# Rebalancing SBUF between the shared tile heap and the weight staging buffers, with a later load of the per-layer-embedding inputs and a reordered start

A Trainium2 kernel in Tile, reviewed for correctness before it was run.

## The reference

~~~python
import math
import jax, jax.numpy as jnp
from jax import lax
import numpy as np
D_MODEL = 1024
BATCH = 1
SEQ = 512
DEPTH = 1
PLE_DIM = 256
MOBA_HEADS = 8
MOBA_HEAD_DIM = D_MODEL // 16
MOBA_WIDTH = MOBA_HEADS * MOBA_HEAD_DIM
MOBA_BLOCK = 256
MOBA_TOPK = 3
MOBA_Q_CHUNK = 64
RET_HEADS = 4
RET_HEAD_DIM = D_MODEL // 8
RET_WIDTH = RET_HEADS * RET_HEAD_DIM
RET_CHUNK = 256
MIX_WIDTH = MOBA_WIDTH + RET_WIDTH
IN_PROJ_WIDTH = 3 * MOBA_WIDTH + 4 * RET_WIDTH
SEQ_PAD_MULTIPLE = 256
D_FF = 2816
CONV_WIDTH = 3
RMS_EPS = 1e-6
GN_EPS = 1e-5
kernel_name = "hymba_moba_retnet_convffn_ple"
def rmsnorm(x, g):
    xf = x.astype(jnp.float32)
    ms = jnp.mean(xf * xf, axis=-1, keepdims=True)
    return (xf * lax.rsqrt(ms + RMS_EPS)).astype(x.dtype) * g
def alibi_slopes(n_heads):
    return jnp.exp2(-8.0 * jnp.arange(1, n_heads + 1, dtype=jnp.float32) / n_heads)
def to_heads(t, n_heads, head_dim):
    b, s, _ = t.shape
    return t.reshape(b, s, n_heads, head_dim).transpose(0, 2, 1, 3)
def from_heads(t):
    b, h, s, d = t.shape
    return t.transpose(0, 2, 1, 3).reshape(b, s, h * d)
def moba_attention(q, k, v):
    B, H, S, Dh = q.shape
    nb = S // MOBA_BLOCK
    k_eff = min(MOBA_TOPK, nb)
    n_sel = k_eff * MOBA_BLOCK
    scale = Dh ** -0.5
    slopes = alibi_slopes(H)[:, None, None]
    kb = k.reshape(B, H, nb, MOBA_BLOCK, Dh)
    vb = v.reshape(B, H, nb, MOBA_BLOCK, Dh)
    kmean = jnp.mean(kb.astype(jnp.float32), axis=3).astype(k.dtype)
    kb_flat = kb.reshape(B * H * nb, MOBA_BLOCK, Dh)
    vb_flat = vb.reshape(B * H * nb, MOBA_BLOCK, Dh)
    head_base = (jnp.arange(B * H, dtype=jnp.int32) * nb).reshape(B, H, 1, 1)
    chunks_per_block = MOBA_BLOCK // MOBA_Q_CHUNK
    blk_pos = jnp.arange(MOBA_BLOCK, dtype=jnp.int32)
    blk_ids = jnp.arange(nb, dtype=jnp.int32)
    def one_chunk(c):
        start = c * MOBA_Q_CHUNK
        qc = lax.dynamic_slice_in_dim(q, start, MOBA_Q_CHUNK, axis=2)
        own = c // chunks_per_block
        q_pos = start + jnp.arange(MOBA_Q_CHUNK, dtype=jnp.int32)
        gate = jnp.einsum('bhqd,bhnd->bhqn', qc, kmean).astype(jnp.float32)
        gate = jnp.where(blk_ids < own, gate, -jnp.inf)
        gate_val, sel = lax.top_k(gate, k_eff)
        sel_valid = jnp.isfinite(gate_val)
        flat = head_base + sel
        k_sel = kb_flat[flat].reshape(B, H, MOBA_Q_CHUNK, n_sel, Dh)
        v_sel = vb_flat[flat].reshape(B, H, MOBA_Q_CHUNK, n_sel, Dh)
        s_sel = jnp.einsum('bhqd,bhqkd->bhqk', qc, k_sel).astype(jnp.float32) * scale
        key_pos_sel = (sel[..., None] * MOBA_BLOCK + blk_pos).reshape(B, H, MOBA_Q_CHUNK, n_sel)
        dist_sel = (q_pos[:, None] - key_pos_sel).astype(jnp.float32)
        s_sel = jnp.where(jnp.repeat(sel_valid, MOBA_BLOCK, axis=-1),
                          s_sel - slopes * dist_sel, -jnp.inf)
        k_own = lax.dynamic_index_in_dim(kb, own, axis=2, keepdims=False)
        v_own = lax.dynamic_index_in_dim(vb, own, axis=2, keepdims=False)
        s_own = jnp.einsum('bhqd,bhkd->bhqk', qc, k_own).astype(jnp.float32) * scale
        dist_own = q_pos[:, None] - (own * MOBA_BLOCK + blk_pos)[None, :]
        s_own = jnp.where(dist_own >= 0, s_own - slopes * dist_own.astype(jnp.float32), -jnp.inf)
        probs = jax.nn.softmax(jnp.concatenate([s_sel, s_own], axis=-1), axis=-1).astype(v.dtype)
        out = (jnp.einsum('bhqk,bhqkd->bhqd', probs[..., :n_sel], v_sel)
               + jnp.einsum('bhqk,bhkd->bhqd', probs[..., n_sel:], v_own))
        return out
    outs = lax.map(one_chunk, jnp.arange(S // MOBA_Q_CHUNK, dtype=jnp.int32))
    return jnp.moveaxis(outs, 0, 2).reshape(B, H, S, Dh)
def retention_chunkwise(q, k, v):
    B, H, S, Dh = q.shape
    C = RET_CHUNK
    nc = S // C
    gamma = 1.0 - jnp.exp2(-5.0 - jnp.arange(H, dtype=jnp.float32))
    log_g = jnp.log(gamma)
    idx = jnp.arange(C, dtype=jnp.float32)
    diff = idx[:, None] - idx[None, :]
    decay_intra = jnp.where(diff >= 0, jnp.exp(log_g[:, None, None] * jnp.maximum(diff, 0.0)), 0.0)
    q_decay = jnp.exp(log_g[:, None] * (idx + 1.0))[..., None]
    k_decay = jnp.exp(log_g[:, None] * (C - 1.0 - idx))[..., None]
    chunk_decay = jnp.exp(log_g * C)[:, None, None]
    k = k * (Dh ** -0.5)
    def chunks(t):
        return jnp.moveaxis(t.reshape(B, H, nc, C, Dh), 2, 0)
    def step(state, inp):
        qc, kc, vc = inp
        s = jnp.einsum('bhqd,bhkd->bhqk', qc, kc) * decay_intra
        inner = jnp.einsum('bhqk,bhkd->bhqd', s, vc)
        cross = jnp.einsum('bhqd,bhde->bhqe', qc * q_decay, state)
        new_state = chunk_decay * state + jnp.einsum('bhkd,bhke->bhde', kc * k_decay, vc)
        return new_state, inner + cross
    state0 = jnp.zeros((B, H, Dh, Dh), jnp.float32)
    _, outs = lax.scan(step, state0, (chunks(q), chunks(k), chunks(v)))
    return jnp.moveaxis(outs, 0, 2).reshape(B, H, S, Dh)
def head_groupnorm(o, g):
    mu = jnp.mean(o, axis=-1, keepdims=True)
    var = jnp.mean(jnp.square(o - mu), axis=-1, keepdims=True)
    return from_heads((o - mu) * lax.rsqrt(var + GN_EPS)) * g
def causal_dwconv(u, w, b):
    S = u.shape[1]
    up = jnp.pad(u, ((0, 0), (CONV_WIDTH - 1, 0), (0, 0)))
    out = b
    for j in range(CONV_WIDTH):
        out = out + w[j] * up[:, j:j + S]
    return out
def setup_inputs(seed: int = 0) -> dict:
    key = jax.random.key(seed)
    ks = jax.random.split(key, 17)
    f32 = jnp.float32
    def nrm(k, shape, scale):
        return jax.random.normal(k, shape, f32) * scale
    def gain(k, shape):
        return 1.0 + 0.02 * jax.random.normal(k, shape, f32)
    return {
        "x": nrm(ks[0], (BATCH, SEQ, D_MODEL), 1.0),
        "p": nrm(ks[1], (DEPTH, BATCH, SEQ, PLE_DIM), 1.0),
        "attn_norm": gain(ks[2], (DEPTH, D_MODEL)),
        "w_in": nrm(ks[3], (DEPTH, D_MODEL, IN_PROJ_WIDTH), D_MODEL ** -0.5),
        "ret_norm": gain(ks[4], (DEPTH, RET_WIDTH)),
        "w_out": nrm(ks[5], (DEPTH, MIX_WIDTH, D_MODEL), MIX_WIDTH ** -0.5),
        "ffn_norm": gain(ks[6], (DEPTH, D_MODEL)),
        "w_up": nrm(ks[7], (DEPTH, D_MODEL, D_FF), D_MODEL ** -0.5),
        "w_gate": nrm(ks[8], (DEPTH, D_MODEL, D_FF), D_MODEL ** -0.5),
        "conv_w": nrm(ks[9], (DEPTH, CONV_WIDTH, D_FF), CONV_WIDTH ** -0.5),
        "conv_b": nrm(ks[10], (DEPTH, D_FF), 0.01),
        "w_down": nrm(ks[11], (DEPTH, D_FF, D_MODEL), D_FF ** -0.5),
        "ple_norm": gain(ks[12], (DEPTH, D_MODEL)),
        "w_ple": nrm(ks[13], (DEPTH, PLE_DIM, D_MODEL), PLE_DIM ** -0.5),
        "w_ple_gate": nrm(ks[14], (DEPTH, D_MODEL, D_MODEL), D_MODEL ** -0.5),
        "final_norm": gain(ks[15], (D_MODEL,)),
    }
def reference(x, p, attn_norm, w_in, ret_norm, w_out, ffn_norm, w_up, w_gate, conv_w,
              conv_b, w_down, ple_norm, w_ple, w_ple_gate, final_norm):
    B, S, _ = x.shape
    S_pad = -(-S // SEQ_PAD_MULTIPLE) * SEQ_PAD_MULTIPLE
    split_points = [MOBA_WIDTH, 2 * MOBA_WIDTH, 3 * MOBA_WIDTH,
                    3 * MOBA_WIDTH + RET_WIDTH, 3 * MOBA_WIDTH + 2 * RET_WIDTH,
                    3 * MOBA_WIDTH + 3 * RET_WIDTH]
    for i in range(DEPTH):
        h = rmsnorm(x, attn_norm[i])
        proj = h @ w_in[i]
        proj = jnp.pad(proj, ((0, 0), (0, S_pad - S), (0, 0)))
        mq, mk, mv, rq, rk, rv, rg = jnp.split(proj, split_points, axis=-1)
        moba_out = from_heads(moba_attention(to_heads(mq, MOBA_HEADS, MOBA_HEAD_DIM),
                                             to_heads(mk, MOBA_HEADS, MOBA_HEAD_DIM),
                                             to_heads(mv, MOBA_HEADS, MOBA_HEAD_DIM)))
        ret = retention_chunkwise(to_heads(rq, RET_HEADS, RET_HEAD_DIM),
                                  to_heads(rk, RET_HEADS, RET_HEAD_DIM),
                                  to_heads(rv, RET_HEADS, RET_HEAD_DIM))
        ret_out = (head_groupnorm(ret, ret_norm[i]) * jax.nn.silu(rg)).astype(x.dtype)
        mix = jnp.concatenate([moba_out, ret_out], axis=-1)[:, :S]
        x = x + mix @ w_out[i]
        h = rmsnorm(x, ffn_norm[i])
        u = causal_dwconv(h @ w_up[i], conv_w[i], conv_b[i])
        x = x + (jax.nn.gelu(u) * (h @ w_gate[i])) @ w_down[i]
        g = jax.nn.sigmoid(rmsnorm(x, ple_norm[i]) @ w_ple_gate[i])
        x = x + (p[i] @ w_ple[i]) * g
    return rmsnorm(x, final_norm)
_drawn_inputs = setup_inputs
def setup_inputs(seed=0):
    import zlib
    import numpy as np
    out = dict(_drawn_inputs(seed))
    spreads = {}
    factors = {'attn_norm': 3.098,
     'ret_norm': 7.192,
     'ffn_norm': 10.718,
     'conv_b': 31.787,
     'ple_norm': 200.0,
     'final_norm': 23.374,
     'p': 6.569,
     'w_ple': 6.536,
     'w_ple_gate': 8.0}
    for name, (base, spread) in spreads.items():
        noise = np.random.default_rng([zlib.crc32(name.encode()), seed]).standard_normal(out[name].shape)
        drawn = base * np.exp(spread * noise) if base else spread * noise
        out[name] = __import__('jax').numpy.asarray(drawn.astype(out[name].dtype))
    for name, factor in factors.items():
        out[name] = (out[name] * factor).astype(out[name].dtype)
    return out
~~~

## The kernel before

This version passed the check below.

~~~python
from contextlib import ExitStack
import numpy as np
import concourse.bass as bass
import concourse.tile as tile
from concourse import mybir
from concourse.masks import make_identity
from concourse._compat import with_exitstack
F32 = mybir.dt.float32
F32R = mybir.dt.float32r
I32 = mybir.dt.int32
AF = mybir.ActivationFunctionType
ALU = mybir.AluOpType
AX = mybir.AxisListType
P = 128
T = 512
D = 1024
NT = T // P
ND = D // P
HM = 8
DH = 64
MW = HM * DH
HR = 4
DR = 128
RW = HR * DR
F = 2816
NF = F // P
PLE = 256
RMS_EPS = 1e-6
GN_EPS = 1e-5
NEG = -3.0e38
HEAP = 76
V_FFN, V_PLE, V_RET, V_CW, V_CB, V_ROWS = 0, 8, 16, 20, 86, 108
@with_exitstack
def hybrid_layer_kernel(ctx, tc, x, p, attn_norm, w_in, ret_norm, w_out, ffn_norm, w_up, w_gate,
                        conv_w, conv_b, w_down, ple_norm, w_ple, w_ple_gate, final_norm, decay, out):
    nc = tc.nc
    x, p, w_in, w_out, w_up, w_gate, w_down, w_ple, w_ple_gate = (
        x[0], p[0, 0], w_in[0], w_out[0], w_up[0], w_gate[0], w_down[0], w_ple[0], w_ple_gate[0])
    out = out[0]
    const = ctx.enter_context(tc.tile_pool(name="const", bufs=1))
    heap = ctx.enter_context(tc.tile_pool(name="heap", bufs=HEAP))
    wpool = ctx.enter_context(tc.tile_pool(name="wpool", bufs=1))
    small = ctx.enter_context(tc.tile_pool(name="small", bufs=4))
    psum = ctx.enter_context(tc.tile_pool(name="psum", bufs=8, space=bass.MemoryType.PSUM))
    n_of = {}
    def nm(s):
        n_of[s] = n_of.get(s, 0) + 1
        return f"{s}_{n_of[s]}"
    def h2k(s, dt=F32):
        return heap.tile([P, T], dt, tag="b2k", name=nm(s))
    def ps(s):
        return psum.tile([P, T], F32, tag="ps", name=nm(s))
    def sm(s, n=4, dt=F32):
        return small.tile([P, n], dt, tag=f"sm{n}", name=nm(s), bufs=12)
    def f(a):
        return a.bitcast(F32)
    def hi_of(src, s, scale=None):
        hi = h2k(s + "h", F32R)
        nc.scalar.activation(hi, src, AF.Copy, scale=1.0 if scale is None else scale)
        return hi
    def split(src, s):
        hi = hi_of(src, s)
        lo = h2k(s + "l", F32R)
        nc.vector.tensor_tensor(lo, src, f(hi), op=ALU.subtract)
        return hi, lo
    def split_scaled(src, g, s):
        hi = hi_of(src, s, scale=g)
        lo = h2k(s + "l", F32R)
        nc.vector.scalar_tensor_tensor(lo, src, g, f(hi), op0=ALU.mult, op1=ALU.subtract)
        return hi, lo
    def mm3(acc, a, b, first, last):
        nc.tensor.matmul(acc, a[0], b[0], start=first, stop=False)
        nc.tensor.matmul(acc, a[0], b[1], start=False, stop=False)
        nc.tensor.matmul(acc, a[1], b[0], start=False, stop=last)
    jobs, parts, ready, pindex = [], [], {}, {}
    def add_job(load, shape, keys, heaped=False):
        jobs.append([load, shape, None])
        for i, key in enumerate(keys):
            pindex[key] = len(parts)
            parts.append((key, len(jobs) - 1, i, heaped))
    def w_cols(keys, src, k0, nk, c0s, per=P):
        def load(raw):
            if all(b - a == per for a, b in zip(c0s, c0s[1:])):
                runs = [(0, len(c0s))]
            else:
                runs = [(j, 1) for j in range(len(c0s))]
            for j, n in runs:
                nc.sync.dma_start(raw[:, :, j * per:(j + n) * per],
                                  src[k0 * P:(k0 + nk) * P, c0s[j]:c0s[j] + n * per].rearrange("(k p) c -> p k c", p=P))
        add_job(load, (nk, len(c0s) * per, per), keys)
    def w_rows(keys, src, k0, c0, heaped=False):
        def load(raw):
            nc.sync.dma_start(raw, src[k0 * P:(k0 + 4) * P, c0:c0 + T].rearrange("(k p) c -> p k c", p=P))
        add_job(load, (4, T, 0), keys, heaped)
    issued, halved = [0], [0]
    def fetch(upto):
        while issued[0] < min(upto, len(jobs)):
            load, (nk, cols, _), _ = job = jobs[issued[0]]
            raw = wpool.tile([P, 2048], F32, tag="wr", name=nm("wr"), bufs=2)[:, :nk * cols]
            raw = raw.rearrange("p (k c) -> p k c", k=nk)
            load(raw)
            job[2] = raw
            issued[0] += 1
    def last_of(engine):
        return next(i for i in reversed(nc.cur_bb.bb.instructions) if i.engine == engine)
    def prepare(upto):
        while halved[0] < min(upto, len(parts)):
            key, j, i, heaped = parts[halved[0]]
            final = halved[0] + 1 == len(parts) or parts[halved[0] + 1][1] != j
            fetch(j + 2 if final else j + 1)
            (nk, cols, per), raw = jobs[j][1:]
            if heaped:
                ready[key] = split(raw[:, i, :], "wg")
            else:
                part = raw[:, :, i * per:(i + 1) * per] if per else raw[:, 2 * i:2 * i + 2, :]
                n, c = part.shape[1:]
                hi, lo = (wpool.tile([P, 1024], F32R, tag=tag, name=nm(tag), bufs=4)[:, :n * c].rearrange(
                    "p (k c) -> p k c", k=n) for tag in ("wh", "wl"))
                nc.scalar.activation(hi, part, AF.Copy)
                aside = key[0] in ("mv", "rq", "rk", "rg", "mq", "mk", "out") and key not in (("mv", 0), ("mv", 1))
                (nc.gpsimd if aside else nc.vector).tensor_tensor(lo, part, f(hi), op=ALU.subtract)
                ready[key] = (hi, lo)
            halved[0] += 1
    def need(key, ahead=1):
        prepare(pindex[key] + 1 + ahead)
        return ready.pop(key)
    QK = {"mq": 0, "mk": MW, "mv": 2 * MW, "rq": 3 * MW, "rk": 3 * MW + RW, "rv": 3 * MW + 2 * RW,
          "rg": 3 * MW + 3 * RW}
    for k in range(2):
        w_rows([("mv", 2 * k), ("mv", 2 * k + 1)], w_in, 4 * k, QK["mv"])
    feature_tiles = [(n, h) for h in range(HR) for n in ("rq", "rk", "rg")]
    feature_tiles += [(n, h) for h in range(HR) for n in ("mk", "mq")]
    for i in range(0, len(feature_tiles), 2):
        two = feature_tiles[i:i + 2]
        w_cols(two, w_in, 0, ND, [QK[n] + P * h for n, h in two])
        if i >= 16:
            w_cols([("out", 1, i // 2 - 8)], w_out, 4, 4, [256 * (i // 2 - 8)], 256)
    w_cols([("out", 1, 2), ("out", 1, 3)], w_out, 4, 4, [512, 768], 256)
    for g in range(2):
        w_cols([("out", 0, 2 * g), ("out", 0, 2 * g + 1)], w_out, 0, 4, [512 * g, 512 * g + 256], 256)
    HALVES = ((0, 12), (12, 10))
    for h, (f0, nf) in enumerate(HALVES):
        for ft in range(f0, f0 + nf, 2):
            w_cols([("up", ft), ("up", ft + 1)], w_up, 0, ND, [ft * P, (ft + 1) * P])
            w_cols([("gate", ft), ("gate", ft + 1)], w_gate, 0, ND, [ft * P, (ft + 1) * P])
        for g in range(4):
            for kc in range(2):
                if h == 1 and g >= 2 and kc == 1:
                    w_rows([("pg", 0, 4 * (g - 2) + j) for j in range(4)], w_ple_gate, 4 * (g - 2), 0, True)
                w_cols([("down", h, kc, 2 * g), ("down", h, kc, 2 * g + 1)], w_down, f0 + kc * nf // 2, nf // 2,
                       [256 * g, 256 * g + P])
    for k in range(2):
        w_rows([("pg", 1, 4 * k + j) for j in range(4)], w_ple_gate, 4 * k, T, True)
    ident = const.tile([P, P], F32, name="ident")
    make_identity(nc, ident)
    xn, vraw = [], []
    grow = const.tile([ND, P], F32, name="grow")
    nc.gpsimd.dma_start(grow, attn_norm[0].rearrange("(r c) -> r c", c=P))
    for k in range(ND):
        t = h2k("xn")
        nc.sync.dma_start(t.rearrange("p (t c) -> p t c", t=NT),
                          x[:, k * P:(k + 1) * P].rearrange("(t p) c -> p t c", p=P))
        xn.append(t)
        t = h2k("vraw")
        nc.sync.dma_start(t, w_in[k * P:(k + 1) * P, QK["rv"]:QK["rv"] + RW])
        vraw.append(t)
    ones = const.tile([P, 1], F32, name="ones")
    nc.vector.memset(ones, 1.0)
    blank = h2k("blank", F32R)
    nc.vector.memset(f(blank), 0.0)
    warm = ps("warm")
    for i in range(6):
        nc.tensor.matmul(warm, blank[:, :P], blank, start=True, stop=True)
    nc.scalar.activation(blank[:, :P], f(blank[:, :P]), AF.Copy)
    vrow = const.tile([V_ROWS, P], F32, name="vrow")
    for r, a in ((V_FFN, ffn_norm), (V_PLE, ple_norm), (V_RET, ret_norm)):
        v = a[0].rearrange("(r c) -> r c", c=P)
        nc.sync.dma_start(vrow[r:r + v.shape[0], :], v)
    nc.sync.dma_start(vrow[V_CW:V_CB, :], conv_w[0].rearrange("j (r c) -> (j r) c", c=P))
    nc.sync.dma_start(vrow[V_CB:V_ROWS, :], conv_b[0].rearrange("(r c) -> r c", c=P))
    fetch(2)
    gv_ps = ps("gv")
    nc.tensor.transpose(gv_ps[:, :ND], grow, ident[:ND, :ND])
    gv = const.tile([P, ND], F32, name="gv")
    nc.vector.tensor_copy(gv, gv_ps[:, :ND])
    def rsqrt(total, n, scale, eps, s):
        v = sm(s + "v", n)
        nc.vector.tensor_scalar(v, total, scale, eps, op0=ALU.mult, op1=ALU.add)
        return rsqrt_of(v, n, s)
    def rsqrt_of(v, n, s):
        sh = sm(s + "s", n, I32)
        nc.vector.tensor_scalar(sh, v.bitcast(I32), 1, None, op0=ALU.logical_shift_right)
        half = sm(s + "f", n)
        nc.vector.tensor_scalar(half, v, -0.5, None, op0=ALU.mult)
        y0 = sm(s + "y", n, I32)
        nc.vector.tensor_scalar(y0, sh, -1.0, float(0x5F3759DF), op0=ALU.mult, op1=ALU.add)
        y = y0.bitcast(F32)
        for i in range(3):
            t = sm(s + "t", n)
            if n == 1:
                nc.vector.scalar_tensor_tensor(t, y, half, y, op0=ALU.mult, op1=ALU.mult)
            else:
                nc.vector.tensor_tensor(t, y, y, op=ALU.mult)
                nc.vector.tensor_tensor(t, t, half, op=ALU.mult)
            y2 = sm(s + "y", n)
            nc.vector.scalar_tensor_tensor(y2, t, 1.5, y, op0=ALU.add, op1=ALU.mult)
            y = y2
        return y
    def row_of(y, s):
        r = ps(s)
        for t in range(NT):
            nc.tensor.transpose(r[:, t * P:(t + 1) * P], y[:, t:t + 1].to_broadcast([P, P]), ident)
        return r
    def column_sums(sq, s):
        r = ps(s)
        for t in range(NT):
            nc.tensor.matmul(r[:, t:t + 1], sq[:, t * P:(t + 1) * P], ones, start=True, stop=True)
        return r[:, :NT]
    xT, h1 = [], []
    ss = const.tile([P, ND, NT], F32, name="ss")
    def enter(k):
        tp = ps("xt")
        for t in range(NT):
            nc.tensor.transpose(tp[:, t * P:(t + 1) * P], xn[k][:, t * P:(t + 1) * P], ident)
        wh = hi_of(vraw[k], "rvw")
        g = gv[:, k:k + 1]
        hi = hi_of(tp, "h1", scale=g)
        r = h2k("xT")
        nc.scalar.activation(r, tp, AF.Copy)
        xT.append(r)
        wl, lo = h2k("rvwl", F32R), h2k("h1l", F32R)
        nc.vector.tensor_tensor(wl, vraw[k], f(wh), op=ALU.subtract)
        nc.vector.scalar_tensor_tensor(lo, tp, g, f(hi), op0=ALU.mult, op1=ALU.subtract)
        h1.append((hi, lo))
        return wh, wl
    def sum_squares(k):
        sq = h2k("sq")
        nc.gpsimd.tensor_tensor(sq, xn[k], xn[k], op=ALU.mult)
        nc.vector.tensor_reduce(ss[:, k, :], sq.rearrange("p (t c) -> p t c", t=NT), axis=AX.X, op=ALU.add)
    def token_tile(k, t):
        return h1[k][0][:, t * P:(t + 1) * P], h1[k][1][:, t * P:(t + 1) * P]
    rv_acc = [ps("rv") for _ in range(NT)]
    w_next = enter(0)
    for k in range(ND):
        w = w_next
        if k + 1 < ND:
            w_next = enter(k + 1)
        if k + 2 == ND:
            with tc.issue_after(last_of(mybir.EngineType.Activation)), tc.issue_after(last_of(mybir.EngineType.DVE)):
                prepare(2)
        for t in range(NT):
            mm3(rv_acc[t], token_tile(k, t), w, k == 0, k == ND - 1)
        sum_squares(k)
    tot = sm("tot")
    nc.vector.tensor_reduce(tot, ss.rearrange("p k t -> p t k"), axis=AX.X, op=ALU.add)
    r1 = const.tile([P, NT], F32, name="r1")
    nc.vector.tensor_copy(r1, rsqrt(tot, NT, 1.0 / D, RMS_EPS, "r1"))
    vec_ps = ps("vec")
    nc.tensor.transpose(vec_ps[:, :V_ROWS], vrow, ident[:V_ROWS, :V_ROWS])
    vec = const.tile([P, V_ROWS], F32, name="vec")
    nc.scalar.activation(vec, vec_ps[:, :V_ROWS], AF.Copy)
    def g_of(row):
        return vec[:, row:row + 1]
    base = h2k("base")
    nc.gpsimd.iota(base, pattern=[[1, T]], base=-384, channel_multiplier=-1, allow_small_or_imprecise_dtypes=True)
    nc.gpsimd.affine_select(base, base, pattern=[[-1, T]], base=384, channel_multiplier=1,
                            compare_op=ALU.is_ge, fill=NEG)
    mv_acc = []
    rv, mv = [], []
    for kk in range(4):
        w = need(("mv", kk))
        for t in range(NT):
            if kk == 0:
                mv_acc.append(ps("mv"))
            for k in (2 * kk, 2 * kk + 1):
                mm3(mv_acc[t], token_tile(k, t), (w[0][:, k % 2, :], w[1][:, k % 2, :]), k == 0, k == ND - 1)
        a = h2k("va")
        nc.scalar.activation(a, rv_acc[kk], AF.Copy, scale=r1[:, kk:kk + 1])
        mean = sm("vm")
        nc.vector.tensor_reduce(mean, a.rearrange("p (h e) -> p h e", h=HR), axis=AX.X, op=ALU.add)
        nc.vector.tensor_scalar(mean, mean, 1.0 / DR, None, op0=ALU.mult)
        c = h2k("vc")
        for h in range(HR):
            nc.vector.tensor_scalar(c[:, h * DR:(h + 1) * DR], a[:, h * DR:(h + 1) * DR], mean[:, h:h + 1], None,
                                    op0=ALU.subtract)
        rv.append(split(c, "rv"))
        if kk == 2:
            r1p = row_of(r1, "r1p")
            r1b = h2k("r1b")
            nc.scalar.activation(r1b, r1p, AF.Copy)
    mix = [None] * ND
    HALF = (slice(0, DH), slice(DH, 2 * DH))
    qs, sil = {}, {}
    def project(name, i):
        w = need((name, i))
        acc = ps("pj")
        for k in range(ND):
            mm3(acc, (w[0][:, k, :], w[1][:, k, :]), h1[k], k == 0, k == ND - 1)
        t = h2k("pt")
        nc.vector.scalar_tensor_tensor(t, acc, DH ** -0.5 if name == "mq" else 1.0, r1b, op0=ALU.mult, op1=ALU.mult)
        if name == "rg":
            sil[i] = h2k("sil")
            nc.scalar.activation(sil[i], t, AF.Silu)
        elif name == "mq":
            two = [h2k("mq2", F32R) for _ in range(2)]
            if i == 0:
                for e in range(2):
                    nc.scalar.activation(two[e][HALF[e]], t[HALF[e]], AF.Copy)
                    nc.vector.tensor_tensor(two[e][HALF[1 - e]], t[HALF[e]], f(two[e][HALF[e]]), op=ALU.subtract)
            both = split(t, "mq") if i else ()
            for e in range(2):
                for part, half in zip(both, HALF):
                    nc.sync.dma_start(f(two[e][half]), f(part[HALF[e]]))
            qs[name, i] = two
        elif name == "mk":
            both = split(t, "mk")
            two = [[h2k("mk2", F32R) for _ in range(2)] for _ in range(2)]
            for part, tiles in zip(both, two):
                for e in range(2):
                    for half in HALF:
                        nc.sync.dma_start(f(tiles[e][half]), f(part[HALF[e]]))
            qs[name, i] = two
        else:
            qs[name, i] = split(t, name)
    corner = []
    for i in range(3):
        corner.append([h2k("corner", F32R) for _ in range(2)])
        for t in corner[i]:
            nc.gpsimd.memset(f(t[:, 256:384] if i == 2 else t[:, :P]), 0.0)
    rs, rt, decs = {}, {}, {}
    def ret_decay(h):
        decs[h] = h2k("dec")
        nc.sync.dma_start(decs[h], decay[h])
    def ret_scores(h):
        q, k = qs.pop(("rq", h)), qs.pop(("rk", h))
        dec = decs.pop(h)
        if h + 1 < HR:
            ret_decay(h + 1)
        rs[h] = []
        for kt in range(NT):
            q0 = min(kt, 2) * P
            own = kt * P
            s = ps("rs")
            mm3(s[:, q0:], (k[0][:, own:own + P], k[1][:, own:own + P]), (q[0][:, q0:], q[1][:, q0:]), True, True)
            t = h2k("rt")
            nc.vector.tensor_tensor(t[:, own:], s[:, own:], dec[:, :T - own], op=ALU.mult)
            hi, lo = corner[2] if kt == NT - 1 else (h2k("rh", F32R), h2k("rl", F32R))
            nc.scalar.activation(hi[:, own:], t[:, own:], AF.Copy)
            nc.vector.tensor_tensor(lo[:, own:], t[:, own:], f(hi[:, own:]), op=ALU.subtract)
            rs[h].append((hi, lo))
    def ret_values(h):
        o = ps("ro")
        vc = slice(h * DR, (h + 1) * DR)
        for kt, (hi, lo) in enumerate(rs.pop(h)):
            q0 = min(kt, 2) * P
            mm3(o[:, q0:], (rv[kt][0][:, vc], rv[kt][1][:, vc]), (hi[:, q0:], lo[:, q0:]), kt == 0, kt == NT - 1)
        sq = h2k("rsq")
        nc.scalar.activation(sq, o, AF.Square)
        t1 = h2k("rt1")
        nc.vector.scalar_tensor_tensor(t1, o, g_of(V_RET + h), sil[h], op0=ALU.mult, op1=ALU.mult)
        rt[h] = sq, t1
    def ret_sums(h):
        sq, t1 = rt[h]
        rt[h] = rsqrt(column_sums(sq, "rcs"), NT, 1.0 / DR, GN_EPS, "rr"), t1
    def ret_gate(h):
        y, t1 = rt.pop(h)
        t2 = h2k("rt2")
        nc.vector.tensor_tensor(t2, row_of(y, "rrow"), t1, op=ALU.mult)
        mix[MW // P + h] = split(t2, "mx")
    biases, probs, probsT, pair = {}, {}, {}, {}
    def moba_bias(h):
        biases[h] = h2k("bias")
        nc.gpsimd.tensor_scalar(biases[h], base, 2.0 ** -(h + 1), None, op0=ALU.mult)
    def softmax(s, h, qt, e):
        keys = P * (qt + 1)
        least = sm("ml", 1)
        nc.vector.tensor_tensor_reduce(e, s[:, :keys], biases[h][:, T - keys:], scale=-1.0,
                                       scalar=3.4e38, op0=ALU.add, op1=ALU.min, accum_out=least)
        total = sm("mt", 1)
        nc.scalar.activation(e, e, AF.Exp, bias=least, scale=-1.0, accum_out=total)
        inv = sm("mi", 1)
        nc.vector.reciprocal(inv, total)
        nc.vector.tensor_scalar(e, e, inv, None, op0=ALU.mult)
    def moba_scores(g, b, step):
        q, (kh, kl) = qs["mq", g], qs["mk", g]
        if step == 0:
            probs[g, b] = {}
            if b == 0:
                pair[g] = [h2k("me") for _ in range(2)]
        pr, both = probs[g, b], pair[g]
        for qt in (2 * b + step,):
            keys = P * (qt + 1)
            wide = max(keys, 256)
            ss = [ps("ms") for _ in range(2)]
            own = slice(qt * P, (qt + 1) * P)
            for e in range(2):
                nc.tensor.matmul(ss[e][:, :wide], q[e][:, own], kh[e][:, :wide], start=True, stop=False)
                nc.tensor.matmul(ss[e][:, :wide], q[e][:, own], kl[e][:, :wide], start=False, stop=True)
            for e in range(2):
                if b == 0:
                    pr[e, qt] = both[e][:, qt * P:qt * P + keys]
                else:
                    pr[e, qt] = h2k("me")[:, :keys]
                softmax(ss[e], 2 * g + e, qt, pr[e, qt])
        if step == 0:
            return
        if b == 1:
            del qs["mq", g], qs["mk", g], pair[g]
            for e in range(2):
                del biases[2 * g + e]
        elif g + 1 < HM // 2:
            for e in range(2):
                moba_bias(2 * g + 2 + e)
    def moba_turn(g, b, e):
        pr = probs[g, b]
        if e == 0:
            probsT[g, b] = []
        if True:
            for kp in range(b, -1, -1):
                tp = ps("mp")
                hi, lo = corner[e] if kp == b else (h2k("mph", F32R), h2k("mpl", F32R))
                c0 = P if kp == b else 0
                for kt, c in ((2 * kp + 1, 0), (2 * kp, 256)):
                    for i in range(2):
                        qt = 2 * b + i
                        if kt <= qt:
                            nc.tensor.transpose(tp[:, c + i * P:c + (i + 1) * P], pr[e, qt][:, kt * P:(kt + 1) * P],
                                                ident)
                nc.scalar.activation(hi[:, c0:], tp[:, c0:], AF.Copy)
                nc.vector.tensor_tensor(lo[:, c0:], tp[:, c0:], f(hi[:, c0:]), op=ALU.subtract)
                probsT[g, b].append((e, kp, hi, lo))
    def moba_values(g, b):
        o = ps("mo")
        for e, kp, hi, lo in probsT.pop((g, b)):
            acc = o[:, e * 256:(e + 1) * 256]
            for kt, c in ((2 * kp + 1, 0), (2 * kp, 256)):
                v = mv[kt][g // 2][:, (2 * (g % 2) + e) * P:(2 * (g % 2) + e + 1) * P]
                nc.tensor.matmul(acc, v, hi[:, c:c + 256], start=kt == 2 * b + 1, stop=False)
                nc.tensor.matmul(acc, v, lo[:, c:c + 256], start=False, stop=kt == 0)
        if b == 0:
            mix[g] = (h2k("mxh", F32R), h2k("mxl", F32R))
        hi, lo = (m[:, b * 256:(b + 1) * 256] for m in mix[g])
        rest, t = h2k("mr"), h2k("mt")
        for e in range(2):
            acc = o[:, e * 256:(e + 1) * 256]
            nc.scalar.activation(rest[HALF[e], :256], acc[HALF[1 - e]], AF.Copy)
            nc.vector.tensor_tensor(t[HALF[e], :256], acc[HALF[e]], rest[HALF[e], :256], op=ALU.add)
        nc.scalar.activation(hi, t[:, :256], AF.Copy)
        nc.vector.tensor_tensor(lo, t[:, :256], f(hi), op=ALU.subtract)
    wout = {}
    def out_half(half, dt):
        if dt % 2 == 0:
            wout[half] = need(("out", half, dt // 2))
        w = wout[half]
        c = slice((dt % 2) * P, (dt % 2 + 1) * P)
        acc = ps("ou")
        for k in range(4):
            mm3(acc, (w[0][:, k, c], w[1][:, k, c]), mix[4 * half + k], k == 0, k == 3)
        return acc
    def out_two(dt, ks, accs=None):
        if accs is None:
            wout[dt] = need(("out", 0, dt // 2))
        accs = accs or [ps("ou") for _ in range(2)]
        for i in range(2):
            c = slice(i * P, (i + 1) * P)
            for k in ks:
                mm3(accs[i], (wout[dt][0][:, k, c], wout[dt][1][:, k, c]), mix[k], k == 0, k == 3)
        return accs
    def out_first(dt):
        acc = out_half(1, dt)
        t = h2k("x1p")
        nc.vector.tensor_tensor(t, acc, xT[dt], op=ALU.add)
        xT[dt] = t
    pT, wp, pw = [], {}, {}
    ple_in = {}
    def ple_load():
        for c in range(2):
            for k in range(2):
                t = ple_in["w", c, k] = h2k("wpr")
                nc.sync.dma_start(t, w_ple[k * P:(k + 1) * P, c * T:(c + 1) * T])
        for j in range(2):
            t = ple_in["p", j] = h2k("pn")
            nc.sync.dma_start(t.rearrange("p (t c) -> p t c", t=2),
                              p[j * 256:(j + 1) * 256, :].rearrange("(t p) c -> p t c", p=P))
    def ple_turn(j):
        tp = ps("pt")
        for t in range(NT):
            c = (t % 2) * PLE + j * P
            nc.tensor.transpose(tp[:, t * P:(t + 1) * P], ple_in["p", t // 2][:, c:c + P], ident)
        pT.append(split(tp, "pT"))
    def ple_weights(c, k):
        w = ple_in.pop(("w", c, k))
        hi = hi_of(w, "wp")
        lo = h2k("wpl", F32R)
        nc.gpsimd.tensor_tensor(lo, w, f(hi), op=ALU.subtract)
        wp[c, k] = hi, lo
    def ple_product(t, c):
        acc = ps("pw")
        for k in range(2):
            mm3(acc, (pT[k][0][:, t * P:(t + 1) * P], pT[k][1][:, t * P:(t + 1) * P]), wp[c, k], k == 0, k == 1)
        pw[t, c] = h2k("pw")
        nc.scalar.activation(pw[t, c], acc, AF.Copy)
    def moba_v(t):
        mv.append([h2k("mv", F32R) for _ in range(2)])
        for g in range(HM // 2):
            acc = mv_acc[t][:, g * P:(g + 1) * P].rearrange("p (e d) -> p e d", e=2)
            v = mv[t][g // 2][:, (g % 2) * 256:(g % 2 + 1) * 256].rearrange("p (s d) -> p s d", s=4)
            hi, lo = v[:, 0:4:3, :], v[:, 1:3, :]
            nc.scalar.activation(hi, acc, AF.Copy, scale=r1[:, t:t + 1])
            nc.vector.scalar_tensor_tensor(lo, acc, r1[:, t:t + 1], f(hi), op0=ALU.mult, op1=ALU.subtract)
    ret_decay(0)
    project("rq", 0)
    moba_v(0)
    project("rk", 0)
    moba_v(1)
    moba_v(2)
    project("rg", 0)
    tiles = feature_tiles[3:15]
    for h in range(HR):
        ret_scores(h)
        project(*tiles[3 * h])
        ret_values(h)
        if h == 0:
            moba_v(3)
        if h:
            ret_gate(h - 1)
        project(*tiles[3 * h + 1])
        ret_sums(h)
        project(*tiles[3 * h + 2])
        if h == 1:
            for e in range(2):
                moba_bias(e)
    ple_load()
    big = [lambda n=n, h=h: project(n, h) for n, h in feature_tiles[15:]]
    mid = [lambda dt=dt: out_first(dt) for dt in range(ND)]
    few = [lambda t=t, c=c: ple_product(t, c) for c in range(2) for t in range(NT)]
    fills = [[big[0]], [], []]
    for i in range(1, 5):
        fills += [[big[i]], mid[i - 1:i], []]
    fills += [[mid[4], few[0]], [mid[5]], [few[1]], [mid[6], few[2]], [mid[7]], [few[3]], [few[4]], [few[5]], [],
              [few[6]], [few[7]], [], [], [], []]
    out_accs = {}
    for i in range(HM + 2):
        for step in range(2):
            if i < HM:
                moba_scores(i // 2, i % 2, step)
            for go in fills[3 * i + step] if step == 0 else []:
                go()
        if i == 0:
            ret_gate(HR - 1)
        if i == HM + 1:
            out_accs[0] = out_two(0, range(3))
        if i >= 2:
            moba_values((i - 2) // 2, i % 2)
        for e in range(2):
            if 1 <= i <= HM:
                moba_turn((i - 1) // 2, (i - 1) % 2, e)
            for go in fills[3 * i + 1 + e]:
                go()
        if 1 <= i < 5:
            ple_weights((i - 1) // 2, (i - 1) % 2)
        if i in (2, 3):
            ple_turn(i - 2)
    out_accs[2] = out_two(2, range(3))
    for dt in range(0, 4, 2):
        out_two(dt, [3], out_accs[dt])
    def squares(t, sums):
        sq = h2k("sq")
        nc.scalar.activation(sq, t, AF.Square)
        if sums is None:
            return sq
        s2 = h2k("sqs")
        nc.vector.tensor_tensor(s2, sums, sq, op=ALU.add)
        return s2
    x1, h2, sums = [], [], None
    def next_norm(dt):
        h2.append(split_scaled(x1[dt], g_of(V_FFN + dt), "h2"))
    for dt in range(ND):
        acc = out_accs[dt // 2 * 2][dt % 2] if dt < 4 else out_half(0, dt)
        t = h2k("x1")
        nc.vector.tensor_tensor(t, acc, xT[dt], op=ALU.add)
        x1.append(t)
        if dt:
            next_norm(dt - 1)
    next_norm(ND - 1)
    for t in x1:
        sums = squares(t, sums)
    wup = {}
    def up_gate(name, ft, ks=range(ND), acc=None):
        if acc is None:
            acc = ps(name)
            wup[ft] = need((name, ft))
        w = wup[ft]
        for k in ks:
            mm3(acc, (w[0][:, k, :], w[1][:, k, :]), h2[k], k == 0, k == ND - 1)
        return acc
    def activate(ft, up, gate):
        u = wpool.tile([P, T + 2], F32, tag="u", name=nm("u"), bufs=2)
        nc.gpsimd.memset(u[:, 0:2], 0.0)
        nc.vector.tensor_tensor(u[:, 2:], up, r2b, op=ALU.mult)
        c = h2k("c")
        nc.scalar.activation(c, u[:, 2:], AF.Identity, scale=g_of(V_CW + 2 * NF + ft), bias=g_of(V_CB + ft))
        c1 = h2k("c1")
        nc.vector.scalar_tensor_tensor(c1, u[:, 1:T + 1], g_of(V_CW + NF + ft), c, op0=ALU.mult, op1=ALU.add)
        c2 = h2k("c2")
        nc.vector.scalar_tensor_tensor(c2, u[:, 0:T], g_of(V_CW + ft), c1, op0=ALU.mult, op1=ALU.add)
        ge = h2k("ge")
        nc.scalar.activation(ge, c2, AF.Gelu_apprx_tanh)
        ga = h2k("ga")
        nc.vector.tensor_tensor(ga, gate, r2b, op=ALU.mult)
        a = h2k("a")
        nc.vector.tensor_tensor(a, ge, ga, op=ALU.mult)
        return split(a, "ac")
    first_ups = [up_gate("up", i, range(ND - 1)) for i in range(2)]
    for i in range(2):
        up_gate("up", i, [ND - 1], first_ups[i])
    r2 = rsqrt(column_sums(sums, "cs2"), NT, 1.0 / D, RMS_EPS, "r2")
    first_gate = up_gate("gate", 0)
    r2p = row_of(r2, "r2p")
    r2b = h2k("r2b")
    nc.scalar.activation(r2b, r2p, AF.Copy)
    sums = None
    h3, x2 = [], x1
    for h, (f0, nf) in enumerate(HALVES):
        act = []
        for ft in range(f0, f0 + nf, 2):
            ups = first_ups if ft == 0 else [up_gate("up", ft + i) for i in range(2)]
            for i in range(2):
                act.append(activate(ft + i, ups[i], up_gate("gate", ft + i) if ft + i else first_gate))
        nk = nf // 2
        for g in range(4):
            accs = [ps("dn") for _ in range(2)]
            for kc in range(2):
                for i in range(2):
                    w = need(("down", h, kc, 2 * g + i))
                    for k in range(nk):
                        mm3(accs[i], (w[0][:, k, :], w[1][:, k, :]), act[kc * nk + k], kc == 0 and k == 0,
                            kc == 1 and k == nk - 1)
            for i in range(2):
                dt = 2 * g + i
                t = h2k("x2")
                nc.vector.tensor_tensor(t, accs[i], x1[dt], op=ALU.add)
                x1[dt] = t
            if h == 1:
                for i in range(2):
                    t = x1[2 * g + i]
                    h3.append(split_scaled(t, g_of(V_PLE + 2 * g + i), "h3"))
                    sums = squares(t, sums)
    fn = [h2k("fn") for _ in range(2)]
    with tc.issue_after(last_of(mybir.EngineType.SP)):
        for c in range(2):
            nc.sync.dma_start(fn[c], final_norm[None, c * T:(c + 1) * T].to_broadcast([P, T]))
    wg, x3, mean = {}, {}, {}
    def gate_product(t, c, lo, hi, acc=None, ks=range(ND)):
        acc = ps("pg") if acc is None else acc
        for k in ks:
            w = wg[c, k]
            mm3(acc[:, lo:hi], (h3[k][0][:, t * P:(t + 1) * P], h3[k][1][:, t * P:(t + 1) * P]),
                (w[0][:, lo:hi], w[1][:, lo:hi]), k == 0, k == ND - 1)
        return acc
    def x2_back(t, c):
        tp = ps("x2t")
        for i in range(4):
            nc.tensor.transpose(tp[:, i * P:(i + 1) * P], x2[4 * c + i][:, t * P:(t + 1) * P], ident)
        return tp
    def finish(t, c, accs, xt, cuts):
        s, m, sq = h2k("sg"), h2k("sm"), h2k("fsq")
        y = x3[t, c] = h2k("x3")
        cols = [slice(*cut) for cut in cuts]
        for acc, v in zip(accs, cols):
            nc.scalar.activation(s[:, v], acc[:, v], AF.Sigmoid, scale=r3[:, t:t + 1])
        for v in cols:
            nc.vector.tensor_tensor(m[:, v], s[:, v], pw[t, c][:, v], op=ALU.mult)
            nc.vector.tensor_tensor(y[:, v], m[:, v], xt[:, v], op=ALU.add)
            before, mean[t] = mean.get(t, RMS_EPS), sm("fm", 1)
            nc.vector.tensor_tensor_reduce(sq[:, v], y[:, v], y[:, v], scale=1.0 / D, scalar=before, op0=ALU.mult,
                                           op1=ALU.add, accum_out=mean[t])
        if len(cuts) == 1:
            yn = x3[t, c] = h2k("x3n")
            nc.gpsimd.tensor_tensor(yn, y, fn[c], op=ALU.mult)
    for k in range(ND):
        wg[0, k] = need(("pg", 0, k), 0)
    for c in range(2):
        for t in range(NT):
            if c == 0:
                for k in (2 * t, 2 * t + 1):
                    wg[1, k] = need(("pg", 1, k), 0)
            cuts = [(0, 256), (256, T)] if (t, c) == (NT - 1, 1) else [(0, T)]
            if (t, c) == (0, 0):
                early = [gate_product(i, 0, 0, T, None, range(ND - 1)) for i in range(2)]
                for i in range(2):
                    gate_product(i, 0, 0, T, early[i], [ND - 1])
                r3 = rsqrt(column_sums(sums, "cs3"), NT, 1.0 / D, RMS_EPS, "r3")
            last = (t, c) == (NT - 1, 1)
            xt = x2_back(t, c) if last else None
            if c == 0 and t < 2:
                accs = [early[t]]
            else:
                accs = [gate_product(t, c, *cut) for cut in cuts]
            xt = xt or x2_back(t, c)
            finish(t, c, accs, xt, cuts)
            if c == 0:
                continue
            o = [h2k("o") for _ in range(2)]
            r4 = rsqrt_of(mean[t], 1, "r4")
            if not last:
                for i in range(2):
                    nc.gpsimd.tensor_scalar(o[i], x3[t, i], r4, None, op0=ALU.mult)
            else:
                nc.scalar.activation(o[0], x3[t, 0], AF.Copy, scale=r4)
                for q in range(2):
                    v = slice(q * 256, (q + 1) * 256)
                    nc.vector.scalar_tensor_tensor(o[1][:, v], x3[t, 1][:, v], r4, fn[1][:, v],
                                                   op0=ALU.mult, op1=ALU.mult)
                    nc.sync.dma_start(out[t * P:(t + 1) * P, T + v.start:T + v.stop], o[1][:, v])
                nc.scalar.dma_start(out[t * P:(t + 1) * P, :T], o[0])
                break
            for i in range(2):
                nc.sync.dma_start(out[t * P:(t + 1) * P, i * T:(i + 1) * T], o[i])
    before = None
    for ins in list(nc.cur_bb.bb.instructions):
        if ins.engine != mybir.EngineType.PE:
            continue
        if before is not None:
            tc.add_manual_dep(ins, before.name, mybir.DependencyInfo(
                mybir.DependencyClass.NoSync, mybir.DependencyReason.DATA), reason="program order")
        before = ins
def decay_table():
    h = np.arange(HR, dtype=np.float64)
    lg = np.log1p(-np.exp2(-5.0 - h))
    d = np.arange(T)[None, :] - np.arange(P)[:, None]
    t = np.where(d >= 0, np.exp(lg[:, None, None] * np.maximum(d, 0)), 0.0) * DR ** -0.5
    return np.ascontiguousarray(t.astype(np.float32))
_INS = ["x", "p", "attn_norm", "w_in", "ret_norm", "w_out", "ffn_norm", "w_up", "w_gate", "conv_w", "conv_b",
        "w_down", "ple_norm", "w_ple", "w_ple_gate", "final_norm"]
def kernel(**inputs):
    import concourse.bacc as _bacc
    from concourse.bass_utils import run_bass_kernel_spmd as _run
    nc = _bacc.Bacc("TRN2", target_bir_lowering=False, num_devices=1)
    arrays, args = {}, []
    for name in _INS:
        a = np.ascontiguousarray(inputs[name])
        arrays[f"in_{name}_dram"] = a
        args.append(nc.dram_tensor(f"in_{name}_dram", a.shape, mybir.dt.from_np(a.dtype), kind="ExternalInput").ap())
    dec = decay_table()
    arrays["decay_dram"] = dec
    args.append(nc.dram_tensor("decay_dram", dec.shape, F32, kind="ExternalInput").ap())
    args.append(nc.dram_tensor("out_0_dram", (1, T, D), F32, kind="ExternalOutput").ap())
    with tile.TileContext(nc, schedule_with_timeline_sim=True) as tc:
        hybrid_layer_kernel(tc, *args)
    r = _run(nc, [arrays], core_ids=[0])
    return r.results[0]["out_0_dram"]
~~~

## The change

The change gives weight loads a third 8 KiB staging buffer and pays for it by taking four 2 KiB slots from the shared heap. To live with the smaller heap, the per-layer-embedding inputs are loaded at the end of attention step 1 instead of before the attention loop, and their splits and transposes move to later steps that still precede their first use. The start is tightened as well: the attention-norm gains arrive through the Activation queue, and the first block of x is transposed before the gain transpose.

~~~diff
--- before.py
+++ after.py
@@ -27,9 +27,9 @@
 PLE = 256
 RMS_EPS = 1e-6
 GN_EPS = 1e-5
 NEG = -3.0e38
-HEAP = 76
+HEAP = 72
 V_FFN, V_PLE, V_RET, V_CW, V_CB, V_ROWS = 0, 8, 16, 20, 86, 108
 @with_exitstack
 def hybrid_layer_kernel(ctx, tc, x, p, attn_norm, w_in, ret_norm, w_out, ffn_norm, w_up, w_gate,
                         conv_w, conv_b, w_down, ple_norm, w_ple, w_ple_gate, final_norm, decay, out):
@@ -95,9 +95,9 @@
     issued, halved = [0], [0]
     def fetch(upto):
         while issued[0] < min(upto, len(jobs)):
             load, (nk, cols, _), _ = job = jobs[issued[0]]
-            raw = wpool.tile([P, 2048], F32, tag="wr", name=nm("wr"), bufs=2)[:, :nk * cols]
+            raw = wpool.tile([P, 2048], F32, tag="wr", name=nm("wr"), bufs=3)[:, :nk * cols]
             raw = raw.rearrange("p (k c) -> p k c", k=nk)
             load(raw)
             job[2] = raw
             issued[0] += 1
@@ -154,9 +154,9 @@
     ident = const.tile([P, P], F32, name="ident")
     make_identity(nc, ident)
     xn, vraw = [], []
     grow = const.tile([ND, P], F32, name="grow")
-    nc.gpsimd.dma_start(grow, attn_norm[0].rearrange("(r c) -> r c", c=P))
+    nc.scalar.dma_start(grow, attn_norm[0].rearrange("(r c) -> r c", c=P))
     for k in range(ND):
         t = h2k("xn")
         nc.sync.dma_start(t.rearrange("p (t c) -> p t c", t=NT),
                           x[:, k * P:(k + 1) * P].rearrange("(t p) c -> p t c", p=P))
@@ -178,8 +178,14 @@
         nc.sync.dma_start(vrow[r:r + v.shape[0], :], v)
     nc.sync.dma_start(vrow[V_CW:V_CB, :], conv_w[0].rearrange("j (r c) -> (j r) c", c=P))
     nc.sync.dma_start(vrow[V_CB:V_ROWS, :], conv_b[0].rearrange("(r c) -> r c", c=P))
     fetch(2)
+    def turned(k):
+        tp = ps("xt")
+        for t in range(NT):
+            nc.tensor.transpose(tp[:, t * P:(t + 1) * P], xn[k][:, t * P:(t + 1) * P], ident)
+        return tp
+    turned_first = turned(0)
     gv_ps = ps("gv")
     nc.tensor.transpose(gv_ps[:, :ND], grow, ident[:ND, :ND])
     gv = const.tile([P, ND], F32, name="gv")
     nc.vector.tensor_copy(gv, gv_ps[:, :ND])
@@ -218,11 +224,9 @@
         return r[:, :NT]
     xT, h1 = [], []
     ss = const.tile([P, ND, NT], F32, name="ss")
     def enter(k):
-        tp = ps("xt")
-        for t in range(NT):
-            nc.tensor.transpose(tp[:, t * P:(t + 1) * P], xn[k][:, t * P:(t + 1) * P], ident)
+        tp = turned(k) if k else turned_first
         wh = hi_of(vraw[k], "rvw")
         g = gv[:, k:k + 1]
         hi = hi_of(tp, "h1", scale=g)
         r = h2k("xT")
@@ -529,9 +533,8 @@
         project(*tiles[3 * h + 2])
         if h == 1:
             for e in range(2):
                 moba_bias(e)
-    ple_load()
     big = [lambda n=n, h=h: project(n, h) for n, h in feature_tiles[15:]]
     mid = [lambda dt=dt: out_first(dt) for dt in range(ND)]
     few = [lambda t=t, c=c: ple_product(t, c) for c in range(2) for t in range(NT)]
     fills = [[big[0]], [], []]
@@ -556,12 +559,14 @@
             if 1 <= i <= HM:
                 moba_turn((i - 1) // 2, (i - 1) % 2, e)
             for go in fills[3 * i + 1 + e]:
                 go()
-        if 1 <= i < 5:
-            ple_weights((i - 1) // 2, (i - 1) % 2)
-        if i in (2, 3):
-            ple_turn(i - 2)
+        if i == 1:
+            ple_load()
+        if 3 <= i < 7:
+            ple_weights((i - 3) // 2, (i - 3) % 2)
+        if i in (3, 4):
+            ple_turn(i - 3)
     out_accs[2] = out_two(2, range(3))
     for dt in range(0, 4, 2):
         out_two(dt, [3], out_accs[dt])
     def squares(t, sums):
~~~

## The check

The check is the build for the chip, then a run in the instruction-level simulator with its race detector on. The run must end, and the outputs must be finite and agree with the reference within bounds. The ways it can end:

A. it passes
B. a data race: two accesses to the same memory (SBUF, PSUM or DRAM) that nothing orders, a PSUM bank conflict among them
C. a semaphore race: a wait that different increments can meet, or an increment or clear that is not ordered with a wait and can change what the wait sees
D. deadlock or hang: instructions wait on each other for ever, whether the build finds the cycle, the simulator stops, or the run times out
E. NaN or inf turns up in an output or on the way
F. wrong values: finite, but they differ from the reference by more than the check allows
G. a read of memory that was never written or still holds another tile's data, or an access out of bounds
H. the build refuses the kernel: no space, an operand or instruction that the hardware rules do not allow, or a check of the builder such as low-precision accumulation
I. the chip stops the program with an error

## The review, before the run

**SBUF total.** `HEAP` drops by 4 × 2 KiB. The `wr` tag gains one `[P, 2048]` F32 buffer, which is 8 KiB per partition. The sum is unchanged, so the allocation still fits.

**Start.** `turned_first = turned(0)` needs only `xn`, `ident` and `ps`, all defined by then. `enter(0)` reuses that tile and later trips call `turned(k)`. PSUM holds at most the warm-up, x and gain tiles there. Moving `grow` to `nc.scalar.dma_start` is a plain uncast load. The Trainium skill's "DMA: Bandwidth & Descriptors" page allows that from ACT, and Tile orders the gain transpose behind it. `last_of(Activation)` still finds a compute instruction.

**Order of the embedding work.** `fills` puts `few[0]` at i=5 and `few[4]` at i=7.
- `wp[0,0]` and `wp[0,1]` are made at the ends of i=3 and i=4, and `pT` at the ends of i=3 and i=4.
- `wp[1,0]` and `wp[1,1]` are made at the ends of i=5 and i=6.
- Every lookup finds its key, and `ple_load` at i=1 precedes them all.

**Weight staging.** `fetch(j + 2 if final else j + 1)` is unchanged. Three buffers only loosen the wait.

**Heap slots: the place that deserves the least trust.**
- Retention peaks at 68, in `ret_scores(3)`.
- i=1 peaks at 71, during `project("mk", 2)`.
- After `ple_load`, 68 are live:
  - 38 long-lived: `base`, 16 `h1`, 8 `xT`, `r1b`, 4 `corner`, 8 `mv`
  - 2 biases, 10 q/k tiles, 8 `mix`, 4 `probs`, 6 embedding inputs

At i=2 the count in code order passes 72. `pair[1]` makes 70, the `mq` temporary and its high part make 72, and the low part has no slot. Progress therefore depends on work that needs no new heap tile:
- PE runs on through the scores, `moba_values(0,0)` and `moba_turn(0,1,·)`. Those transposes are the last readers of four `probs` tiles, so four slots return. The kp=1 results go to existing `corner` tiles.
- The low half of `mix[0]` would then be the 73rd tile. PE can still reach `moba_scores(1,1,1)`. The banks held are two kp=0 transposes, one `ou`, two scores, one `pj` and two scores, exactly 8, because `o` has been drained. The e=0 matmuls alone need only the seventh bank and free three tiles; both heads free six.
- At i=3 `project("mk", 3)` blocks at 72. `moba_values(0,1)` returns four tiles and `moba_turn(1,0,·)` two more.
- The low half of `pT[0]` blocks at 72. PE needs only PSUM to finish `project("mq", 3)`, the last reader of all 16 `h1` tiles.

PE program order does not prevent any of these steps, and none waits on a later heap tile. The earlier version also exceeded its 76 slots in code order (77 at i=1, 80 at i=2) and built, so it already relied on this kind of run-ahead.

**Later phases with 72 slots.**
- FFN half 0: 33 persistent plus 24 `act` and about three temporaries, near 60.
- End of half 1: 8 residual, 8 `pw`, 20 `act`, 12 `h3`, 18 gate-weight tiles and one sum, 67.
- Final gate: 8 `x2`, 8 `pw` or `x3n`, 16 `h3`, 32 `wg`, 2 `fn` = 66, with at most a few more as `finish` runs. The c=0 weights are released before the last c=0 `finish`.

All fit.

**Races, uninitialised reads, numerics.** No access pattern, dtype or formula changes. The zeroed columns of `corner` are still untouched by the `[:, c0:]` writes. Tile generates every wait, and the PE program-order chain at the end is the same.

Chances: A 87%, B 1%, C 1%, D 8%, E 0.5%, F 0.5%, G 0.5%, H 1%, I 0.5%.

Forecast: A

## The result

The version passed the check. It also gave the right result on a Trainium2 chip.

## An earlier try

An earlier version of this change deadlocked:

~~~text
DeadlockException: Deadlock detected!
Tile u_3_3277 (needed by I-3278, InstMemset from kernel.py::603) is waiting for a slot of tag 'u' of pool 'wpool' (bufs=2); all of that tag's slots are held by u_1_3119, u_2_3167.
Tile mt_13_1938 (needed by I-1940, InstTensorTensor from kernel.py::451) is waiting for a slot of tag 'b2k' of pool 'heap' (bufs=72); all of that tag's slots are held by base_1_419, bias_3_1693, bias_4_1695, bias_5_1922, bias_6_1924, corner_1_602, corner_2_603, corner_3_606, corner_4_607, h1h_1_147, h1h_2_162, h1h_3_192, h1h_4_222, h1h_5_252, h1h_6_282, h1h_7_312, h1h_8_342, h1l_1_152, h1l_2_167, h1l_3_197, h1l_4_227, h1l_5_257, h1l_6_287, h1l_7_317, h1l_8_347, me_7_1843, me_8_1844, mk2_10_1768, mk2_11_1769, mk2_12_1770, mk2_5_1586, mk2_6_1587, mk2_7_1588, mk2_8_1589, mk2_9_1767, mq2_3_1663, m [cut]
Tile ms_15_2074 (needed by I-2076, InstMatmult from kernel.py::401) is waiting for a slot of tag 'ps' of pool 'psum' (bufs=8); all of that tag's slots are held by mo_1_1926, mp_4_1951, mp_6_1981, ms_13_2003, ms_14_2004, ou_2_1960, pj_19_2031, pt_19_1994.
[cut]
~~~

From that version to this one:

~~~diff
--- before.py
+++ after.py
@@ -534,7 +534,6 @@
         if h == 1:
             for e in range(2):
                 moba_bias(e)
-    ple_load()
     big = [lambda n=n, h=h: project(n, h) for n, h in feature_tiles[15:]]
     mid = [lambda dt=dt: out_first(dt) for dt in range(ND)]
     few = [lambda t=t, c=c: ple_product(t, c) for c in range(2) for t in range(NT)]
@@ -561,10 +560,12 @@
                 moba_turn((i - 1) // 2, (i - 1) % 2, e)
             for go in fills[3 * i + 1 + e]:
                 go()
-        if 1 <= i < 5:
-            ple_weights((i - 1) // 2, (i - 1) % 2)
-        if i in (2, 3):
-            ple_turn(i - 2)
+        if i == 1:
+            ple_load()
+        if 3 <= i < 7:
+            ple_weights((i - 3) // 2, (i - 3) % 2)
+        if i in (3, 4):
+            ple_turn(i - 3)
     out_accs[2] = out_two(2, range(3))
     for dt in range(0, 4, 2):
         out_two(dt, [3], out_accs[dt])
~~~

## Which parts matter

Each of these was run through the same check:

- the change without its part at lines 31 to 31 (from `HEAP = 76`) of the kernel before: was refused by the build ("ValueError: Not enough space for pool "wpool" with 60.0625 kb per partition, max_allocated=0 in MemoryType.SB. There was 53.6875 kb per partition left /   Pool allocated at kernel.py:42 /   line 755, in kernel: hybrid_layer_kernel(tc, *args)")
- the change without its part at lines 99 to 99 (from `raw = wpool.tile([P, 2048], F32, tag="wr", name=nm("wr"), bufs=2)[:, :`) of the kernel before: passed the check
- the change without its part at lines 158 to 158 (from `nc.gpsimd.dma_start(grow, attn_norm[0].rearrange("(r c) -> r c", c=P))`) of the kernel before: passed the check

## Why

**Space.** The heap cut is what pays for the third staging buffer. With `HEAP = 76` kept and `bufs=3` added, the build refused `wpool`: it needs 60.0625 kb and 53.6875 kb were left. Four heap slots of 2 KiB raise that to 61.6875 kb, so 1.625 kb remain after `wpool`. With `HEAP = 72` and `bufs=2` the kernel also passed, so the third buffer is not needed for correctness.

**Heap slots against PSUM banks.** This is the risky place, and the earlier try decides it.

- In that try `ple_load()` ran before the attention loop, `ple_weights(0, 0)` at the end of i=1 and `ple_turn(0)` at the end of i=2.
- `mt` is named once per softmax and once per `moba_values`. Trips 0 to 2 contain 12 softmaxes, so `mt_13_1938` is the tile `t` of the first `moba_values`, at i=2.
- `ms` is named twice per `moba_scores` call. Six calls precede i=3, so `ms_15_2074` belongs to the second call at i=3.
- In code order `mt_13` therefore comes before `ms_15`. `mt_13` waited for heap slots written earlier but still needed at i=3, among them the `mk2` and `mq2` tiles of group 1. The matmuls into `ms_15` and its partner are the last readers of six of these.
- `ms_15` waited for a PSUM bank. One holder was `mo_1_1926`, whose drain includes the addition that writes `mt_13`. The other seven needed heap tiles that come after `mt_13` in code order, so the circle closed.

The list of heap holders is cut, but a hand count gives exactly 72:

- 38 long-lived tiles, 4 biases, 8 `mk2`, 4 `mq2`, 2 `me` and 8 `mix` tiles;
- 1 `mr`;
- 7 embedding tiles: two parts of one split weight, three raw weights and two tiles of `p`.

The split at i=1 frees one raw tile and makes two, which is why the count is 7 and not 6.

**What the passing order changes.** `if 3 <= i < 7:` leaves six embedding tiles at that point. `mr` is then the 71st tile and `mt` the 72nd, so `o` drains and its bank returns. The low half of `mix[0]` would be the 73rd tile and has to wait.

`if i in (3, 4):` moves the `ple_turn` bank behind the scores of i=3. In the earlier try 18 projections precede that turn, and their heap tiles share its name, so `pt_19_1994` in the PSUM list is `ple_turn(0)`. Without `mo_1` and `pt_19`, six of the listed banks remain. `ms_15` and its partner make eight, and their matmuls release heap slots.

**What a small slip would do.** The earlier try had one heap tile too many at `mt_13` and one bank taken early, and it deadlocked. The three moves were tried only together; restoring the load, the split or the turn alone was not run. The `u_3_3277` waiter belongs to the FFN, later in the code, and looks like a consequence.

**First use.** `few[0]` runs at i=5, after `wp[0, 0]`, `wp[0, 1]` and both `pT` are made at i=3 and i=4. `few[4]` runs at i=7, after `wp[1, 0]` and `wp[1, 1]` at i=5 and i=6.

**Start.** `turned_first` is the same four transposes issued earlier, and `enter(0)` reuses the tile. The kernel also passed with the `grow` load left on its former queue, so that move is not what holds it up.

**Not settled.** No run shows whether 71 slots would do, how full the heap gets in the FFN and final gate, or whether the kernel became faster. The step-by-step account of the passing schedule is a hand count, not a trace.

## On a chip

The Trainium skill's "PSUM — Partial Sum Buffer" page says a kernel inherits the accumulate bits that the previous kernel on that core left; the code opens each accumulation group with a `start` matmul, and the version is reported to have given the right result on a Trainium2 chip. Whether the rearrangement saves time on the chip rests on nothing shown.

## The review in hindsight

The forecast was right, and the deciding step was to count heap slots and PSUM banks together instead of stopping at "the count in code order passes 72".

The sentence "The banks held are two kp=0 transposes, one `ou`, two scores, one `pj` and two scores, exactly 8, because `o` has been drained" names the margin that the earlier try lacked. There `mo_1_1926` was still held and `pt_19_1994` took a further bank. The review's "low half of `mix[0]` would then be the 73rd tile" also fits: with one more embedding tile the refusal falls on `mt`, as the deadlock text shows.

The later figures, "near 60", 67 and 66, are coarser. The pass is consistent with them but does not confirm them.

## What to carry to other kernels

When a pool loses slots, count live tiles at each tile's first write, in code order. Where the count exceeds the pool, find the reader that frees a slot and check that it can still get its own PSUM bank while every blocked evacuation holds one. Moving a prefetch or a split by a trip or two can change both counts, so recount each pool after such a move. Check the byte total as well: here the third staging buffer was refused without the smaller heap.
